# A change to a kernel

A Trainium2 kernel in raw Bass. Each change is traced through the code before it is run; then its result is given, and at the end why.

## The inputs

From the reference program:

~~~python
D_MODEL = 1024
BATCH = 1
SEQ = 256
DEPTH = 2
N_MIXERS = 2
N_POOL_GROUPS = 4
POOL_GROUP = D_MODEL // N_POOL_GROUPS
POOL_WINDOWS = (2, 4, 8, 16)
N_HEADS = 16
QK_NOPE = 64
QK_ROPE = 32
V_HEAD = 64
Q_LORA = D_MODEL // 4
KV_LORA = D_MODEL // 8
ROPE_THETA = 10000.0
D_FF = 11 * D_MODEL // 4
Q_BLOCK = 128
EPS = 1e-6
N_MOD = 9
N_POOL_LAYERS = (DEPTH + 1) // 2
N_MLA_LAYERS = DEPTH // 2
ATTN_SCALE = (QK_NOPE + QK_ROPE) ** -0.5
DEPTH_2 = 1
N_HEADS_A = 8
N_KV_HEADS_A = 2
HEAD_DIM_A = 64
IDX_HEADS = 8
IDX_DIM = 64
TOPK_MAX = 256
CONV_CH = 512
CONV_WIDTH = 31
N_MEM = 256
MEM_HEADS = 4
MEM_HEAD_DIM = 128
N_BRANCHES = 3
N_GROUPS = 4
EXPERTS_PER_GROUP = 8
N_EXPERTS = N_GROUPS * EXPERTS_PER_GROUP
TOP_K_INNER = 2
D_FF_EXPERT = 256
IN_COLS = sum(SPLIT_SIZES)
_drawn_inputs = setup_inputs
def setup_inputs(seed=0):
    out = dict(first_inputs(seed))
    for name, value in second_inputs(seed + 1).items():
        if name != "x":
            out[name + "_2"] = value
    return out
def setup_inputs(seed=0):
    import zlib
    import numpy as np
    out = dict(_drawn_inputs(seed))
    spreads = {}
    factors = {'pool_b': 2.883,
     'mla_q_norm': 4.269,
     'g_mix_2': 3.305,
     'b_gate_2': 8.0,
     'g_qa_2': 8.0,
     'g_ka_2': 8.0,
     'g_idx_k_2': 5.437,
     'conv_b_2': 8.0,
     'ln_g_2': 15.05,
     'ln_b_2': 37.712,
     'g_mem_2': 8.0,
     'g_qm_2': 8.0,
     'g_km_2': 8.0,
     'b_rg_2': 64.0,
     'b_re_2': 58.167,
     'g_ffn_2': 7.681}
    for name, (base, spread) in spreads.items():
        noise = np.random.default_rng([zlib.crc32(name.encode()), seed]).standard_normal(out[name].shape)
        drawn = base * np.exp(spread * noise) if base else spread * noise
        out[name] = __import__('jax').numpy.asarray(drawn.astype(out[name].dtype))
    for name, factor in factors.items():
        out[name] = (out[name] * factor).astype(out[name].dtype)
    return out
~~~

## The kernel

This version passes the check below. Parts that the changes do not touch are left out, as marked.

~~~python
from contextlib import ExitStack
import numpy as np
import concourse.bass as bass
from concourse import mybir
F32 = mybir.dt.float32
F32R = mybir.dt.float32r
I32 = mybir.dt.int32
AF = mybir.ActivationFunctionType
ALU = mybir.AluOpType
AX_X = mybir.AxisListType.X
P = 128
T = 2
S = 256
D = 1024
KD = D // P
# ... lines 16 to 47 left out
    def put(self, *name):
        self.n += 1
        if name:
            self.same(*name)
        return 1
# ... lines 53 to 67 left out
class Engine:
# ... lines 69 to 72 left out
        self.later, self.rate, self.after = Later(), 1.5, None
        self.holder = {}
    def wait_ge(self, sem, value):
        if value > self.top.get(sem.name, 0):
            self.e.wait_ge(sem, value)
            self.top[sem.name] = value
    def own(self):
        self.wait_ge(self.sem, self.values.n)
    def frees(self, bank, sem, values, *name):
        self.holder[bank] = (sem, values, name)
    def take(self, bank):
        if bank in self.holder:
            sem, values, name = self.holder[bank]
            self.wait_ge(sem, values(*name))
# ... lines 87 to 93 left out
    def add(self, step, name=None):
# ... lines 95 to 184 left out
def build(nc, I, out_ap):
    ctx = ExitStack()
    with ctx:
# ... lines 188 to 191 left out
        pe_done, act_done, dve_done = sem("pe_done"), sem("act_done"), sem("dve_done")
        tp, ta, tv = Values(), Values(), Values()
        PS = ctx.enter_context(nc.psum_tensor("banks", [P, 8, 512], F32))
        PB = [PS[:, i, :] for i in range(8)]
# ... lines 196 to 198 left out
        ident = sb("ident", [P, P])
        x = sb("x", [P, T, D])
        hh = sb("hh", [P, KD, S], F32R)
        hl = sb("hl", [P, KD, S], F32R)
# ... lines 203 to 213 left out
        cc = sb("cc", [P, 48])
        sc = sb("sc", [P, KD])
        st = sb("st", [P, 280])
        flag = st[:, 276:278].bitcast(I32)
# ... lines 218 to 224 left out
        lh = lambda k, t: hh[:, k, t * P:(t + 1) * P]
        ll = lambda k, t: hl[:, k, t * P:(t + 1) * P]
# ... lines 227 to 230 left out
        class Arena:
            def __init__(self, at=0):
                self.at = at
            def __call__(self, *shape):
                n = int(np.prod(shape))
                a = AR[:, self.at:self.at + n]
                self.at += n
                assert self.at <= ARENA, self.at
                if len(shape) == 2:
                    a = a.rearrange("p (a b) -> p a b", b=shape[1])
                elif len(shape) == 3:
                    a = a.rearrange("p (a b c) -> p a b c", b=shape[1], c=shape[2])
                return a
        xn = Arena()(T, D)
# ... lines 245 to 249 left out
        ada_raw = [AR[:, XN_END + 1024 + n * CHUNK:XN_END + 1024 + (n + 1) * CHUNK].rearrange("p (k n) -> p k n", n=512)
                   for n in range(NADA)]
        acc = [AR[:, XN_END + 7168 + n * 512:XN_END + 7680 + n * 512] for n in range(2)]
# ... lines 253 to 259 stand in the diff
            NSMALL += n_rows
        def col(nm, k):
            return cc[:, where[nm] + k:where[nm] + k + 1]
        A = Arena(XN_END)
# ... lines 264 to 270 left out
        A = Arena(XN_END)
# ... lines 272 to 281 left out
        pT4 = [G[0][:, 0:512], G[0][:, 512:1024]]
        krv = kr.rearrange("p t (h d) -> p t h d", d=96)
        qrv = qr.rearrange("p t (h d) -> p t h d", d=96)
# ... lines 285 to 290 stand in the diff
        gqm = A(2, 128)
        rp32 = A(2, T, 32)
        cw = A(4, CONVW)
# ... lines 294 to 306 left out
        KMv = KM.rearrange("p t (h d) -> p t h d", d=P)
        cwr = om[0:CONVW, 0, :]
        dg = [v[:, t, h * P:(h + 1) * P] for v in (mask, score) for t in range(T) for h in range(2)]
# ... lines 310 to 320 stand in the diff
        selT = [A(264) for _ in range(2)]
        ysb = A(D)
        xo = A(T, D)
        gx = xn
# ... lines 325 to 366 left out
        def split_high(act, upto):
            while may_split(act, upto):
# ... lines 369 to 374 left out
                act.e.activation(uh[r][:, 0:w], raw[m % NRAW][:, h * w:(h + 1) * w], AF.Copy).then_inc(
                    act_done, ta.put("hi", u))
                act.split_at += 1
        def split_low(dve, upto):
            while may_split(dve, upto):
# ... lines 380 to 383 left out
                dve.e.tensor_tensor(ul[r][:, 0:w], raw[m % NRAW][:, h * w:(h + 1) * w], uh[r][:, 0:w].bitcast(F32),
                                    ALU.subtract).then_inc(dve_done, tv.put("lo", u))
# ... lines 386 to 412 left out
        def linear(pe, key, K, lhi, llo, ready, banks, first=True, last=True, mid=None, tiles=T, done=None):
# ... lines 414 to 443 left out
        def loaded(name):
            if name not in L:
                L[name] = sem(f"load_{name}")
            return L[name]
        def keep_busy(pe, b, n):
            pe.take(b)
            pe.wait_ge(loaded("ident"), 16)
            pe.wait_ge(loaded("sum4"), 16)
            for _ in range(n):
                pe.e.matmul(PB[b][:, 0:P], ident[:, :], sum4[:, :], start=True, stop=True)
# ... lines 454 to 458 left out
        def ada_parts_pe(pe, a, b):
# ... lines 460 to 462 left out
            pe.wait_ge(loaded("ident"), 16)
            pe.wait_ge(loaded("ada_b"), 16)
# ... lines 465 to 481 left out
        def ada_copy_act(act, a, b, buf):
            act.wait_ge(pe_done, tp("ada_p", a))
            act.own()
            act.e.activation(buf, PB[b], AF.Copy).then_inc(act_done, ta.put("ada_c", a))
        def ada_total_pe(pe, a, b, buf):
            pe.wait_ge(act_done, ta("ada_c", a))
            pe.wait_ge(loaded("sum4"), 16)
# ... lines 489 to 491 left out
        def ada_end_dve(dve, a, b):
# ... lines 493 to 495 left out
            if kind == 2:
                g = G[s % 3][:, half * 512:half * 512 + 512]
                dve.wait_ge(loaded(f"G{s}"), 16)
# ... lines 499 to 504 left out
            dve.e.tensor_tensor(d, PB[b].rearrange("p (a b) -> p a b", b=P),
                                ident[:, :].unsqueeze(1).to_broadcast([P, 4, P]), ALU.mult).then_inc(
# ... lines 507 to 533 left out
        def ada_sums_dve(dve, a):
# ... lines 535 to 553 left out
            dve.wait_ge(loaded("ident"), 16)
            dve.wait_ge(loaded("ada_b"), 16)
# ... lines 556 to 591 left out
        def rstd_act(act, q, c):
            act.wait_ge(dve_done, tv("v", q))
            act.e.activation(st[:, 160:160 + c], st[:, 128:128 + c], AF.Sqrt).then_inc(act_done, ta.put("root", q))
# ... lines 595 to 602 left out
        def diag_dve(dve, q):
# ... lines 604 to 606 left out
            for t in range(T):
                dve.e.tensor_scalar(dgx[t], ident[:, :], st[:, 6 + t:7 + t], None, ALU.mult).then_inc(
                    dve_done, tv.put("dg", q, t))
        def turn_pe(pe, q, K, src, ready, bk=(4, 5, 6, 7), diag=False, last=("tl",), by=None):
            ready()
            pe.wait_ge(loaded("ident"), 16)
            for g in range(K // 2):
                b = bk[g % 4]
                pe.take(b)
                for k in range(2):
                    for t in range(T):
                        o = PB[b][:, k * S + t * P:k * S + (t + 1) * P]
                        if diag:
                            mm = pe.e.matmul(o, src(t, 2 * g + k), dgx[t], start=True, stop=True)
                        else:
                            mm = pe.e.transpose(o, src(t, 2 * g + k), ident[:, :])
                mm.then_inc(pe_done, tp.put("T", q, g))
                sem_, values = by or (dve_done, tv)
                pe.frees(b, sem_, values, last[0], q, g)
        def bank_parts(b, n=2):
            return PB[b][:, 0:n * S].rearrange("p (k n) -> p k n", n=S)
        def full_parts(g):
            return full[:, g % 2, :].rearrange("p (k n) -> p k n", n=S)
        def plain_act(act, q, K, dst, bk=(4, 5, 6, 7)):
            for g in range(K // 2):
                act.wait_ge(pe_done, tp("T", q, g))
                act.e.activation(dst[:, 2 * g:2 * g + 2, :], bank_parts(bk[g % 4]), AF.Copy).then_inc(
                    act_done, ta.put("th", q, g))
        def plain_dve(dve, q, K, dst_h, dst_l, bk=(4, 5, 6, 7)):
            for g in range(K // 2):
                dve.wait_ge(act_done, ta("th", q, g))
                dve.e.tensor_tensor(dst_l[:, 2 * g:2 * g + 2, :], bank_parts(bk[g % 4]),
                                    dst_h[:, 2 * g:2 * g + 2, :].bitcast(F32), ALU.subtract).then_inc(
                    dve_done, tv.put("tl", q, g))
        def scaled_act(act, q, K, dst):
            for g in range(K // 2):
                act.wait_ge(dve_done, tv("tf", q, g))
                act.e.activation(dst[:, 2 * g:2 * g + 2, :], full_parts(g), AF.Copy).then_inc(
                    act_done, ta.put("th", q, g))
                split_high(act, act.unit_at + g + 1)
        def low_dve(dve, q, g, dst_h, dst_l):
            dve.wait_ge(act_done, ta("th", q, g))
            dve.e.tensor_tensor(dst_l[:, 2 * g:2 * g + 2, :], full_parts(g), dst_h[:, 2 * g:2 * g + 2, :].bitcast(F32),
                                ALU.subtract).then_inc(dve_done, tv.put("tl", q, g))
# ... lines 651 to 663 left out
        def parts_ready(pe, q):
            return lambda k: pe.wait_ge(dve_done, tv("tl", q, k // 2))
# ... lines 666 to 686 left out
        def post_act(act, s, *name):
            act.wait_ge(loaded("sum4"), 16)
            act.e.activation(st[:, 258:259], sum4[:, 0:1], AF.Sqrt).then_inc(act_done, ta.put())
# ... lines 690 to 712 left out
        def ffn_pe(pe, q, nb, up, down, ready, between, tail=None):
            def spread(b):
                pe.wait_ge(dve_done, tv("ug", q, b, 1))
                pe.take(6)
                for f in range(2):
                    for t in range(T):
                        mm = pe.e.transpose(PB[6][:, f * S + t * P:f * S + (t + 1) * P],
                                            ug[b % 2][:, t, f * P:(f + 1) * P], ident[:, :])
                mm.then_inc(pe_done, tp.put("gT", q, b))
                pe.frees(6, dve_done, tv, "gl", q, b)
            def outp(b):
                n = b % 2
                linear(pe, down(b), 2, lambda k, t: gT_h[n][:, k, t * P:(t + 1) * P],
                       lambda k, t: gT_l[n][:, k, t * P:(t + 1) * P],
                       lambda k: pe.wait_ge(dve_done, tv("gl", q, b)), YB, first=(b == 0), last=(b == nb - 1),
                       done=("out", q, b))
            for b in range(nb):
                linear(pe, up(b), KD, lh, ll, ready, [[AB[0]], [AB[1]]],
                       mid=(lambda b=b: spread(b - 1)) if b else None, done=("h", q, b))
                for t in range(T):
                    pe.frees(AB[t], dve_done, tv, "ug", q, b, t)
                if b:
                    outp(b - 1)
                between(b)
            spread(nb - 1)
            if tail is not None:
                tail()
            outp(nb - 1)
        def ffn_act(act, q, nb, up, down, between, tail=None):
            def spread(b):
# ... lines 743 to 745 left out
                act.e.activation(gT_h[b % 2][:, :, :], PB[6][:, :].rearrange("p (a b) -> p a b", b=S),
                                 AF.Copy).then_inc(act_done, ta.put("gh", q, b))
# ... lines 748 to 762 left out
        def ffn_dve(dve, q, nb, up, down, between, combine=False, tail=None):
            def spread(b):
                n = b % 2
                dve.wait_ge(act_done, ta("gh", q, b))
                dve.e.tensor_tensor(gT_l[n][:, :, :], PB[6][:, :].rearrange("p (a b) -> p a b", b=S),
                                    gT_h[n][:, :, :].bitcast(F32), ALU.subtract).then_inc(
# ... lines 769 to 792 left out
        def nothing(b):
# ... lines 794 to 836 left out
        def start_pe(pe):
            pe.wait_ge(loaded("ident"), 16)
            pe.wait_ge(loaded("c"), 16)
            pe.e.transpose(PB[7][:, 0:8], stk0, ident[0:8, 0:8]).then_inc(pe_done, tp.put("cT"))
            pe.wait_ge(loaded("norm_g"), 16)
            pe.e.transpose(PB[6][:, 0:96], stk1, ident[0:96, 0:96]).then_inc(pe_done, tp.put("ngT"))
# ... lines 843 to 847 left out
            pe.wait_ge(loaded("small"), 16 * len(SMALL))
            pe.e.transpose(PB[7][:, 0:NSMALL], stk2[0:NSMALL, :], ident[0:NSMALL, 0:NSMALL]).then_inc(
                pe_done, tp.put("smallT"))
            pe.frees(7, dve_done, tv, "cc")
        def start_act(act):
            act.wait_ge(pe_done, tp("cT"))
            act.e.activation(sc[:, :], PB[7][:, 0:8], AF.Silu).then_inc(act_done, ta.put("sc"))
            diag_act(act, 0, lambda t: act.wait_ge(loaded(f"x{t}"), 16), junk=x_junk)
# ... lines 856 to 859 left out
        def start_dve(dve):
            dve.wait_ge(pe_done, tp("ngT"))
            dve.e.tensor_copy(ngc[:, :], PB[6][:, 0:96]).then_inc(dve_done, tv.put("ngc"))
            dve.wait_ge(loaded("ident"), 16)
# ... lines 864 to 869 left out
            dve.e.tensor_copy(cc[:, 0:NSMALL], PB[7][:, 0:NSMALL]).then_inc(dve_done, tv.put("cc"))
            dve.e.memset(ones[:, :], 1.0).then_inc(dve_done, tv.put("ones"))
        mem_junk = spare_wide
        def mem_norm_act(act):
            yield 0.5
            act.wait_ge(loaded("mem"), 16)
# ... lines 876 to 882 left out
        def mem_norm_dve(dve):
# ... lines 884 to 888 left out
            for t in range(T):
                yield 0.7
                dve.own()
                dve.e.tensor_scalar(mrow[:, t, :], mrow[:, t, :], st[:, 10 + t:11 + t], None, ALU.mult).then_inc(
# ... lines 893 to 904 left out
        def kv_pe(pe):
            ready = parts_ready(pe, "mem")
            linear(pe, ("kv",), KD, lh, ll, ready, [[4], [5]], done=("k",))
            turn_pe(pe, 1, KD, lambda t, k: x[:, t, k * P:(k + 1) * P], lambda: pe.wait_ge(dve_done, tv("dg", 1, 1)),
# ... lines 909 to 913 left out
        def kv_act(act):
# ... lines 915 to 919 left out
            for t in range(T):
                act.e.activation(KM[:, t, :], PB[4 + t], AF.Copy).then_inc(act_done, ta.put("k", t))
            units_act(act, ("kv",), KD)
            act.wait_ge(pe_done, tp("v"))
            for t in range(T):
                act.e.activation(VM[:, t, :], PB[6 + t], AF.Copy).then_inc(act_done, ta.put("v", t))
# ... lines 926 to 963 left out
        def pool_dve(dve):
# ... lines 965 to 975 left out
            dve.wait_ge(loaded("pool"), 48)
            for g in range(4):
# ... lines 978 to 992 left out
                dve.e.tensor_tensor(z, z, hp[:, 2 * g:2 * g + 2, 8:264], ALU.subtract).then_inc(
# ... lines 994 to 1085 left out
        def heads_act(act, A):
            q, hd = A.q, A.hd
            for h in range(A.nh + 3):
                yield A.weight
                if h < A.nh:
# ... lines 1091 to 1093 left out
                    act.e.activation(qk[h % 2][0:hd, :], PB[6][0:hd, :], AF.Copy).then_inc(act_done, ta.put("qk", q, h))
# ... lines 1095 to 1106 left out
                if 2 <= h <= A.nh + 1:
# ... lines 1108 to 1111 left out
                    act.e.activation(A.pT[k % 2], PB[7][:, :], AF.Copy).then_inc(act_done, ta.put("pT", q, k))
            yield 1.2
        def heads_dve(dve, A, extra=None):
# ... lines 1115 to 1139 left out
            for t in range(T):
                for hb in range((A.nh * vd + 511) // 512):
                    dve.e.tensor_tensor(
                        A.o_row(t)[:, hb * n0:(hb + 1) * n0, :], PB[YB[t][hb]].rearrange("p (h d) -> p h d", d=vd),
                        rv[:, hb * n0:(hb + 1) * n0, t:t + 1].to_broadcast([P, n0, vd]), ALU.mult).then_inc(
# ... lines 1145 to 1150 left out
        def xn_part(t, k):
            return xn[:, t, k * P:(k + 1) * P]
        def mla_pe(pe):
# ... lines 1154 to 1205 left out
            turn_pe(pe, "mo", KD, xn_part, lambda: pe.wait_ge(dve_done, tv("o", "mla", 1, 1)))
# ... lines 1207 to 1211 left out
        def mla_act(act):
# ... lines 1213 to 1238 left out
            for t in range(T):
                for c in (0, 2):
                    act.wait_ge(pe_done, tp("q", t, c))
                    act.e.activation(qr[:, t, c * 512:(c + 1) * 512], PB[QB[t][c]], AF.Copy).then_inc(
# ... lines 1243 to 1250 left out
        def mla_dve(dve):
# ... lines 1252 to 1274 left out
            dve.wait_ge(loaded("rope16"), 16)
            for t in range(T):
# ... lines 1277 to 1279 left out
                dve.e.tensor_copy(krv[:, t, :, 64:96], lat[:, t, 384:416].unsqueeze(1).to_broadcast([P, 16, 32])).then_inc(
# ... lines 1281 to 1330 left out
        def norm_dve(dve, q, ready):
# ... lines 1332 to 1343 left out
            for t in range(T):
# ... lines 1345 to 1348 left out
                for a, n, g in gains:
                    yield n * hd * 1.1e-3
                    dve.wait_ge(loaded("gains"), 16 * 5)
                    dve.own()
                    dve.e.tensor_tensor(v(t)[:, a:a + n, :], v(t)[:, a:a + n, :], g.to_broadcast([P, n, hd]),
                                        ALU.mult).then_inc(dve_done, tv.put("normed", q, t, a))
        def rope_steps_dve(dve, key, a, n, ready):
            for t in range(T):
                yield n * 0.22
                dve.wait_ge(loaded("rope32"), 16)
# ... lines 1359 to 1390 left out
        def index_act(act):
            def turned(h):
# ... lines 1393 to 1395 left out
                act.e.activation(pr6[0][0:64, 0:S] if h < 0 else qk[h % 2][0:64, 0:S], PB[6][0:64, 0:S],
                                 AF.Copy).then_inc(act_done, ta.put("ix", h))
# ... lines 1398 to 1415 left out
        def index_dve(dve):
# ... lines 1417 to 1432 left out
            dve.wait_ge(loaded("cap"), 16)
# ... lines 1434 to 1469 left out
        def taps_act(act, taps, n):
            for i, (k, j) in taps.some(n):
# ... lines 1472 to 1474 left out
                act.e.activation(dg[i % 8], ident[:, :], AF.Copy, scale=cw[:, k, j:j + 1]).then_inc(
# ... lines 1476 to 1485 left out
        def gates_pe(pe, g, c):
            j = 2 * g + c
            pe.wait_ge(loaded("b_gate"), 16)
# ... lines 1489 to 1520 left out
        def mix_pe(pe):
            keep_busy(pe, AB[1], 32)
            turn_pe(pe, "mix", KD, lambda t, k: x[:, t, k * P:(k + 1) * P], lambda: pe.wait_ge(dve_done, tv("dg", "mix", 1)),
                    diag=True, last=("tf",))
            def conv_turn():
                pe.wait_ge(loaded("conv_w"), 16)
# ... lines 1527 to 1561 left out
            turn_pe(pe, "oa", 4, om_part, lambda: pe.wait_ge(dve_done, tv("o", "qa", 1, 0)))
            pe.later.add(norm_idle("qm"))
            pe.later.add(norm_idle("km"))
            pe.later.add(heads_pe(pe, QMEM, lambda: pe.wait_ge(dve_done, tv("normed", "km", 1, 0))), "qm")
# ... lines 1566 to 1572 left out
            turn_pe(pe, "om", 4, om_part, lambda: pe.wait_ge(dve_done, tv("o", "qm", 1, 0)))
# ... lines 1574 to 1586 left out
            turn_pe(pe, "ln", 4, om_part, lambda: pe.wait_ge(dve_done, tv("ln", 1)), last=("lnf",), by=(act_done, ta))
# ... lines 1588 to 1594 left out
        def mix_act(act):
            diag_act(act, "mix", lambda t: act.wait_ge(dve_done, tv("x", 5, t)))
            scaled_act(act, "mix", KD, hh)
            def conv_turned():
                for k0, b in ((0, 5), (2, 6)):
                    act.wait_ge(pe_done, tp("uT", k0))
                    act.wait_ge(dve_done, tv("u0"))
                    act.e.activation(uT[:, k0:k0 + 2, 30:286], bank_parts(b), AF.Copy).then_inc(
                        act_done, ta.put("uT", k0))
            for n in range(len(PROJ)):
                units_act(act, ("pj",), KD, mid=conv_turned if n == 3 else None)
                act.wait_ge(pe_done, tp("pj", n))
                for t in range(T):
# ... lines 1608 to 1612 left out
                    elif n == 2:
                        act.e.activation(QK[:, t, 10, :], src[:, 0:64], AF.Copy).then_inc(act_done, ta.put())
# ... lines 1615 to 1619 left out
                    elif n == 5:
                        act.e.activation(QK[:, t, 8:10, :], f64(src[:, 0:128]), AF.Copy).then_inc(act_done, ta.put())
# ... lines 1622 to 1655 left out
            for g in range(2):
                act.wait_ge(pe_done, tp("T", "ln", g))
                for k in range(2):
                    act.e.activation(full_parts(g)[:, k, :], bank_parts(4 + g)[:, k, :], AF.Silu,
                                     bias=col("ln_b_2", 2 * g + k), scale=col("ln_g_2", 2 * g + k)).then_inc(
# ... lines 1661 to 1663 left out
                act.e.activation(bh[:, 2 * g:2 * g + 2, :], full_parts(g), AF.Copy).then_inc(
# ... lines 1665 to 1668 left out
        def mix_dve(dve):
# ... lines 1670 to 1697 left out
            plain_dve(dve, "oa", 4, bh, bl)
# ... lines 1699 to 1707 left out
            plain_dve(dve, "om", 4, bh, bl)
# ... lines 1709 to 1712 left out
            for t in range(T):
                s6, s2 = st[:, 20 + 8 * t:26 + 8 * t], st[:, 40 + 2 * t:42 + 2 * t]
# ... lines 1715 to 1718 left out
                dve.e.tensor_copy(st[:, 50 + t:51 + t], s2[:, 1:2]).then_inc(dve_done, tv.put())
            rstd_dve(dve, "ln", st[:, 52:54], st[:, 50:52], 1)
            dve.own()
            for t in range(T):
                dve.e.tensor_scalar(om[:, t, :], PB[6 + t], st[:, 40 + 2 * t:41 + 2 * t], st[:, 52 + t:53 + t],
                                    ALU.subtract, ALU.mult).then_inc(dve_done, tv.put("ln", t))
            for g in range(2):
                low_dve(dve, "ln", g, bh, bl)
# ... lines 1727 to 1732 stand in the diff
        half = lambda a, i: a[:, :, :].rearrange("p k n -> p (k n)")[:, i * D:(i + 1) * D].rearrange("p (k n) -> p k n", n=P)
        GH, GL = [half(hh, i) for i in range(2)], [half(hl, i) for i in range(2)]
        upart = [ug[i][:, 0, :] for i in range(2)]
        one_ = lambda i: sm_[:, :, i]
        gmx, gs, tmp1, dv, ez, w1, w2, rk = (one_(i) for i in (0, 1, 2, 3, 12, 13, 14, 15))
        oh, ge = sm_[:, :, 4:8], sm_[:, :, 8:12]
        ein, o1, o2, e2, v8 = (sm_[:, :, i:i + 8] for i in (16, 24, 32, 40, 48))
        pe_ = sm_[:, :, 64:96]
        cnt = PB[3][:, 0:12]
        TAIL = (7, 4, 5, 6)
        def wide(v, n):
            return v.unsqueeze(2).to_broadcast([P, T, n])
        def first_of(dve, dst, v, mx, n):
# ... lines 1746 to 1748 left out
            dve.e.tensor_tensor(dst, dst, tie[:, 8 - n:8].unsqueeze(1).to_broadcast([P, T, n]), ALU.mult).then_inc(
                dve_done, tv.put())
            dve.own()
# ... lines 1752 to 1783 stand in the diff
                pe.e.matmul(cnt[:, 4 * t:4 * t + 4], tri[:, 0, :], oh[:, t, :], start=True, stop=(t == 0))
            pe.e.matmul(cnt[:, 4:8], tri[:, 1, :], oh[:, 0, :], start=False, stop=True)
            for t in range(T):
# ... lines 1787 to 1827 stand in the diff
            first_of(dve, oh, gl, gmx, 4)
            tv.same("oh")
            dve.own()
            dve.e.tensor_tensor(ge, gl, wide(gmx, 4), ALU.subtract).then_inc(dve_done, tv.put("ge"))
            p4 = pe_.rearrange("p t (g e) -> p t g e", e=8)
            for t in range(T):
                dve.e.tensor_tensor(p4[:, t, :, :], lg[:, t, 4:36].rearrange("p (g e) -> p g e", e=8),
                                    oh[:, t, :].unsqueeze(2).to_broadcast([P, 4, 8]), ALU.mult).then_inc(
                    dve_done, tv.put())
# ... lines 1837 to 1842 stand in the diff
            dve.e.tensor_tensor(c4, cnt[:, 0:8].rearrange("p (t g) -> p t g", g=4), oh, ALU.mult).then_inc(
# ... lines 1844 to 1854 stand in the diff
                dve.e.max(v8[:, t, :], ein[:, t, :]).then_inc(dve_done, tv.put())
            first_of(dve, o1, ein, v8[:, :, 0], 8)
# ... lines 1857 to 1859 left out
            dve.e.tensor_tensor(dv, v8[:, :, 1], v8[:, :, 0], ALU.subtract).then_inc(dve_done, tv.put("dv"))
# ... lines 1861 to 1878 left out
            for t in range(T):
                dve.e.tensor_tensor(comb[:, t, :].rearrange("p (g e) -> p g e", e=8),
                                    o1[:, t, :].unsqueeze(1).to_broadcast([P, 4, 8]),
                                    oh[:, t, :].unsqueeze(2).to_broadcast([P, 4, 8]), ALU.mult).then_inc(
                    dve_done, tv.put("comb", t))
        def sel_dve(dve, g):
            if g >= 2:
                dve.wait_ge(pe_done, tp("gather", g - 2, 1))
                dve.wait_ge(pe_done, tp("back", g - 2))
            dve.own()
            for t in range(T):
                dve.e.tensor_scalar(sel[g % 2][:, t, :], iota, sm_[:, t, 15:16], sm_[:, t, 4 + g:5 + g], ALU.is_equal,
                                    ALU.mult).then_inc(dve_done, tv.put("sel", g, t))
        def back_pe(pe, g, b=7):
            pe.wait_ge(dve_done, tv("sel", g, 1))
            pe.wait_ge(dve_done, tv("comb", 1))
            pe.take(b)
            for t in range(T):
                pe.e.transpose(PB[b][:, t * P:(t + 1) * P], sel[g % 2][:, t, :], ident[:, :])
            for t in range(T):
                mm = pe.e.matmul(PB[b][:, 256:264], sel[g % 2][:, t, :], comb[:, t, g * 8:g * 8 + 8],
                                 start=(t == 0), stop=(t == 1))
            mm.then_inc(pe_done, tp.put("back", g))
            pe.frees(b, act_done, ta, "back", g)
        def back_act(act, g, b=7):
            act.wait_ge(pe_done, tp("back", g))
            if g >= 2:
                act.wait_ge(pe_done, tp("scatter", g - 2, 1, 1))
                act.wait_ge(dve_done, tv("ue", 8 * g - 9))
            act.e.activation(selT[g % 2], PB[b][:, 0:264], AF.Copy).then_inc(act_done, ta.put("back", g))
# ... lines 1909 to 1917 left out
        def gathered_act(act, g, q, b=7):
# ... lines 1919 to 1921 left out
            act.e.activation(GH[g % 2][:, 4 * q:4 * q + 4, :], PB[b].rearrange("p (k n) -> p k n", n=P),
                             AF.Copy).then_inc(act_done, ta.put("high", g, q))
        def gathered_dve(dve, g, q, b=7):
            dve.wait_ge(act_done, ta("high", g, q))
            dve.e.tensor_tensor(GL[g % 2][:, 4 * q:4 * q + 4, :], PB[b].rearrange("p (k n) -> p k n", n=P),
                                GH[g % 2][:, 4 * q:4 * q + 4, :].bitcast(F32), ALU.subtract).then_inc(
# ... lines 1928 to 1959 left out
        def y_act(act, g):
# ... lines 1961 to 1964 left out
            act.e.activation(ysb, PS[:, bk:bk + 2, :].rearrange("p a b -> p (a b)"), AF.Copy).then_inc(
# ... lines 1966 to 1983 left out
        def experts_pe(pe):
            def spread(b):
                i = b % 2
                pe.wait_ge(dve_done, tv("ue", b))
                pe.take(6)
                for f in range(2):
                    mm = pe.e.transpose(PB[6][:, f * P:(f + 1) * P], upart[i][:, f * P:(f + 1) * P], ident[:, :])
                mm.then_inc(pe_done, tp.put("ueT", b))
                pe.frees(6, dve_done, tv, "uel", b)
            def outp(b):
# ... lines 1994 to 1998 left out
                if b % 8 == 7:
                    for c in range(2):
                        pe.frees(bk + c, act_done, ta, "ysb", g)
# ... lines 2002 to 2004 left out
            for b in range(32):
# ... lines 2006 to 2011 left out
                       lambda k: pe.wait_ge(dve_done, tv("low", g, k // 4)), [[AB[i]]],
                       mid=(lambda: spread(b - 1)) if b else None, tiles=1, done=("up", b))
# ... lines 2014 to 2019 stand in the diff
            for t in range(T):
                for h in range(2):
                    scatter_pe(pe, 3, t, h, TAIL[2 * t + h])
        def experts_act(act):
            def spread(b):
# ... lines 2025 to 2027 left out
                act.e.activation(gT_h[b % 2][:, :, 0:P], PB[6][:, 0:256].rearrange("p (a b) -> p a b", b=P),
                                 AF.Copy).then_inc(act_done, ta.put("ueh", b))
# ... lines 2030 to 2034 left out
            for b in range(32):
# ... lines 2036 to 2042 left out
                if b >= 2:
                    act.wait_ge(dve_done, tv("ue", b - 2))
# ... lines 2045 to 2050 stand in the diff
            y_act(act, 3)
        def experts_dve(dve):
            def spread(b):
# ... lines 2054 to 2056 left out
                dve.e.tensor_tensor(gT_l[i][:, :, 0:P], PB[6][:, 0:256].rearrange("p (a b) -> p a b", b=P),
                                    H.bitcast(F32), ALU.subtract).then_inc(dve_done, tv.put("uel", b))
# ... lines 2059 to 2085 left out
        def mu_key(b):
            return ("mu", b)
        def md_key(b):
            return ("md", b)
        def dense_start(eng):
            eng.wait_ge(pe_done, tp("scatter", 3, 1, 1))
            eng.wait_ge(act_done, ta("ysb", 3))
            eng.wait_ge(dve_done, tv("xo", 3, 1, 1))
# ... lines 2094 to 2109 stand in the diff
                dve.e.tensor_tensor(x[:, t, :], x[:, t, :], ypsum2(t), ALU.add).then_inc(
                    dve_done, tv.put("x", "dense", t))
        def too_many(eng):
# ... lines 2113 to 2133 left out
        def scalar(e):
            act = Engine(e, act_done, ta, main_units)
            act.e.dma_start(stk1, I["norm_g"].rearrange("i m (k p) -> (i m k) p", p=P)).then_inc(loaded("norm_g"), 16)
            for t in range(T):
                act.e.dma_start(x[:, t, :], I["x"][0, t * P:(t + 1) * P, :]).then_inc(loaded(f"x{t}"), 16)
# ... lines 2139 to 2178 left out
        def gpsimd(e):
            pool = Engine(e, None, None, 0)
            def load(name, dst, src):
                pool.e.dma_start(dst, src).then_inc(loaded(name), 16)
            def gate_norm(s):
                load(f"G{s}", G[s % 3], I["norm_g"][s // 3, 2 * (s % 3) + 1:2 * (s % 3) + 2, :].to_broadcast([P, D]))
            for nm, rows in SMALL:
                load("small", stk2[where[nm]:where[nm] + rows, :], I[nm].rearrange("a (k p) -> (a k) p", p=P))
# ... lines 2187 to 2194 left out
            pool.wait_ge(dve_done, tv("cc"))
# ... lines 2196 to 2200 left out
            load("pool", rc, I["rc_c"].rearrange("g n -> (g n)").unsqueeze(0).to_broadcast([P, 4 * S])
                 .rearrange("p (g n) -> p g n", n=S))
            load("pool", pbb[0:1, :], I["pool_b"].rearrange("a g n -> a (g n)"))
            load("pool", psb, I["pool_scale"].to_broadcast([P, D]))
# ... lines 2205 to 2216 left out
            for i, nm in enumerate(("g_qa_2", "g_ka_2", "g_idx_k_2")):
                load("gains", gqk[:, i:i + 1, :], I[nm].unsqueeze(0).to_broadcast([P, 1, 64]))
            for i, nm in enumerate(("g_qm_2", "g_km_2")):
                load("gains", gqm[:, i, :], I[nm].to_broadcast([P, 128]))
# ... lines 2221 to 2223 left out
            pool.wait_ge(pe_done, tp("T", "mix", 3))
            load("conv_w", cwr, I["conv_w_2"][0].rearrange("j a n -> j (a n)"))
            pool.wait_ge(pe_done, tp("ht"))
# ... lines 2227 to 2233 stand in the diff
            load("moe", rbias[:, 4:36], I["b_re_2"].to_broadcast([P, 32]))
            load("moe", tie, I["tie_c"].to_broadcast([P, 8]))
            load("moe", tri, I["tri_c"].rearrange("p (a b) -> p a b", b=P))
            load("moe", iota, I["iota_c"].to_broadcast([P, P]))
        def sync(e):
            sp = Engine(e, None, None, 0)
            sp.e.dma_start(stk0, I["c"].rearrange("a (k p) -> (a k) p", p=P)).then_inc(loaded("c"), 16)
            sp.e.dma_start(ident[:, :], I["ident_c"]).then_inc(loaded("ident"), 16)
            sp.e.dma_start(adab[0:36, :], I["ada_b"].rearrange("i (j n) -> (i j) n", n=512)).then_inc(loaded("ada_b"), 16)
            sp.e.dma_start(sum4[:, :], I["sum4_c"]).then_inc(loaded("sum4"), 16)
            stream(sp, 0, main_chunks)
            for t in range(T):
                sp.wait_ge(dve_done, tv("xo", 3, t, 1))
                sp.e.dma_start(out_ap[0, t * P:(t + 1) * P, :], xo[:, t, :]).then_inc(loaded("out"), 16)
            sp.wait_ge(loaded("out"), 32)
            with sp.e.If(too_many(sp)):
                dense_start(sp)
                stream(sp, main_chunks, len(chunks))
                for t in range(T):
                    sp.wait_ge(dve_done, tv("x", "dense", t))
                    sp.e.dma_start(out_ap[0, t * P:(t + 1) * P, :], x[:, t, :]).then_inc(loaded("out"), 16)
                sp.wait_ge(loaded("out"), 64)
# ... lines 2256 to 2265 left out
_INS = ["x", "c", "ada_w", "ada_b", "norm_g", "ffn_w_in", "ffn_w_out", "pool_w", "pool_b", "pool_scale",
        "mla_w_in", "mla_q_norm", "mla_kv_norm", "mla_w_uq", "mla_w_uk", "mla_w_uv", "mla_w_o", "mem_2",
        "g_mix_2", "w_in_2", "b_gate_2", "g_qa_2", "g_ka_2", "g_idx_k_2", "conv_w_2", "conv_b_2", "ln_g_2",
        "ln_b_2", "g_mem_2", "w_mem_kv_2", "g_qm_2", "g_km_2", "w_br_a_2", "w_br_b_2", "w_br_m_2", "w_o_2",
        "g_ffn_2", "w_rg_2", "b_rg_2", "w_re_2", "b_re_2", "w_up_2", "w_down_2"]
# ... lines 2271 to 2308 left out
~~~

## The check

Each version is built for the chip and then run in the instruction-level simulator with its race detector on. The run must end, and the outputs must be finite and agree with the reference within bounds. A version can fail by a data race, a semaphore race, a deadlock, NaN or inf, wrong values, a read of memory that it has not written, or a refusal by the build. The simulator fills memory that was never written with NaN and refuses most reads of bytes that still belong to an earlier tile.

## Change 1, to the kernel above

~~~diff
--- before.py
+++ after.py
@@ -253,7 +253,7 @@
         wide_bufs = [flat2(ug[0][:, :, :]), flat2(ug[1][:, :, :]), flat2(sg[:, :, :])]
         stk0, stk1, stk2 = G[2][0:8, 256:384], G[2][0:96, 0:128], G[2][0:48, 128:256]
         SMALL = (("mla_q_norm", 2), ("mla_kv_norm", 1), ("g_mix_2", 8), ("conv_b_2", 4),
-                 ("ln_g_2", 4), ("ln_b_2", 4), ("g_mem_2", 8))
+                 ("ln_g_2", 4), ("ln_b_2", 4), ("g_mem_2", 8), ("g_ffn_2", 8))
         where, NSMALL = {}, 0
         for nm, n_rows in SMALL:
             where[nm] = NSMALL
@@ -285,6 +285,7 @@
         A = Arena(XN_END)
         QK = A(T, 19, 64)
         V = A(T, 128)
+        QM_AT = A.at
         QM = A(T, 4, 128)
         wi = A(T, 8)
         gqk = A(3, 64)
@@ -310,11 +311,12 @@
         grow = ht
         A = Arena(XN_END)
         hf = A(KD, S)
+        lg = A(T, 36)
+        sm_ = A(T, 128)
+        A = Arena(QM_AT)
         wr = A(KD, 36)
         rbias = A(36)
         tie = A(8)
-        lg = A(T, 36)
-        sm_ = A(T, 128)
         tri = A(2, P)
         iota = A(P)
         sel = [A(T, P) for _ in range(2)]
@@ -1727,6 +1729,10 @@
             branch_dve(dve, 1)
             plain_dve(dve, "ga", KD, hh, hl)
             units_dve(dve, ("wo",), KD)
+            dve.wait_ge(loaded("moe"), 16 * 7)
+            g0 = where["g_ffn_2"]
+            dve.e.tensor_tensor(wr, wr, cc[:, g0:g0 + KD].unsqueeze(2).to_broadcast([P, KD, 36]), ALU.mult).then_inc(
+                dve_done, tv.put("wr"))
             dve.wait_ge(pe_done, tp("wo"))
             for t in range(T):
                 dve.e.tensor_tensor(x[:, t, :], x[:, t, :], ypsum2(t), ALU.add).then_inc(dve_done, tv.put("x", 6, t))
@@ -1752,32 +1758,38 @@
             dve.e.tensor_reduce(tmp1, dst, AX_X, ALU.max).then_inc(dve_done, tv.put())
             dve.own()
             dve.e.tensor_tensor(dst, dst, wide(tmp1, n), ALU.is_equal).then_inc(dve_done, tv.put())
+        def hf_part(t, q):
+            return hf[:, 4 * q:4 * q + 4, t * P:(t + 1) * P]
+        def hf_bank(t, q):
+            return PB[4 + 2 * t + q].rearrange("p (k n) -> p k n", n=P)
         def route_pe(pe):
-            keep_busy(pe, 7, 32)
-            pe.wait_ge(dve_done, tv("gx", 1))
-            for g in range(4):
-                b = 4 + g
-                pe.take(b)
-                for k in range(2):
-                    for t in range(T):
-                        mm = pe.e.transpose(PB[b][:, k * S + t * P:k * S + (t + 1) * P], xn_part(t, 2 * g + k), ident[:, :])
-                mm.then_inc(pe_done, tp.put("T", "hf", g))
-                if g % 2:
-                    pe.frees(b, dve_done, tv, "hf", g)
-                else:
-                    pe.frees(b, act_done, ta, "hf", g)
-            pe.wait_ge(loaded("moe"), 16 * 7)
+            keep_busy(pe, 7, 10)
+            for t in range(T):
+                pe.wait_ge(dve_done, tv("x", 6, t))
+                for q in range(2):
+                    b = 4 + 2 * t + q
+                    pe.take(b)
+                    for k in range(4):
+                        mm = pe.e.transpose(PB[b][:, k * P:(k + 1) * P], x[:, t, (4 * q + k) * P:(4 * q + k + 1) * P],
+                                            ident[:, :])
+                    mm.then_inc(pe_done, tp.put("T", "hf", t, q))
+                    if (t, q) == (0, 1):
+                        pe.frees(b, act_done, ta, "hf", t, q)
+                    else:
+                        pe.frees(b, dve_done, tv, "hf", t, q)
             pe.take(2)
+            pe.wait_ge(dve_done, tv("wr"))
             for t in range(T):
                 for k in range(KD):
-                    if k % 4 == 2:
-                        pe.wait_ge(dve_done, tv("hf", k // 2))
+                    if (t, k) == (0, 4):
+                        pe.wait_ge(act_done, ta("hf", 0, 1))
                     elif k % 4 == 0:
-                        pe.wait_ge(act_done, ta("hf", k // 2))
+                        pe.wait_ge(dve_done, tv("hf", t, k // 4))
                     mm = pe.e.matmul(PB[2][:, t * 36:t * 36 + 36], hf[:, k, t * P:(t + 1) * P], wr[:, k, :],
                                      start=(k == 0), stop=(k == KD - 1))
-            mm.then_inc(pe_done, tp.put("logits"))
-            pe.frees(2, dve_done, tv, "lg")
+                mm.then_inc(pe_done, tp.put("logits", t))
+            pe.frees(2, dve_done, tv, "lg", 1)
+            keep_busy(pe, 0, 10)
             pe.take(3)
             pe.wait_ge(dve_done, tv("oh"))
             for t in range(T):
@@ -1787,41 +1799,39 @@
                 mm = pe.e.matmul(cnt[:, 8:12], tri[:, 1, :], oh[:, t, :], start=(t == 0), stop=(t == 1))
             mm.then_inc(pe_done, tp.put("cnt"))
             pe.frees(3, dve_done, tv, "flag")
+            keep_busy(pe, 0, 10)
             gather_pe(pe, 0, 0, 4)
             gather_pe(pe, 0, 1, 5)
-            keep_busy(pe, 6, 18)
-            back_pe(pe, 0)
         def route_act(act):
             for t in range(T):
                 act.wait_ge(dve_done, tv("x", 6, t))
                 squares_act(act, st[:, 4 + t:5 + t], x[:, t, :], "xsq", "moe", t)
+                if t == 0:
+                    act.wait_ge(pe_done, tp("T", "hf", 0, 1))
+                    act.e.activation(hf_part(0, 1), hf_bank(0, 1), AF.Copy).then_inc(act_done, ta.put("hf", 0, 1))
             rstd_act(act, ("diag", "moe"), T)
-            for g in (0, 2):
-                act.wait_ge(pe_done, tp("T", "hf", g))
-                act.e.activation(hf[:, 2 * g:2 * g + 2, :], bank_parts(4 + g), AF.Copy).then_inc(
-                    act_done, ta.put("hf", g))
             act.wait_ge(dve_done, tv("ge"))
             act.e.activation(ge, ge, AF.Exp).then_inc(act_done, ta.put("ge"))
             gathered_act(act, 0, 0, 4)
             gathered_act(act, 0, 1, 5)
             act.wait_ge(dve_done, tv("dv"))
             act.e.activation(ez, dv, AF.Exp).then_inc(act_done, ta.put("ez"))
-            back_act(act, 0)
         def route_dve(dve):
+            for t, q in ((0, 0), (1, 0), (1, 1)):
+                dve.wait_ge(pe_done, tp("T", "hf", t, q))
+                dve.e.tensor_copy(hf_part(t, q), hf_bank(t, q)).then_inc(dve_done, tv.put("hf", t, q))
             dve.wait_ge(act_done, ta("xsq", "moe", 1))
             rstd_dve(dve, ("diag", "moe"), st[:, 6:8], st[:, 4:6], D)
             dve.own()
             dve.wait_ge(loaded("g_ffn"), 16)
-            for t in range(T):
+            def normed(t):
                 dve.e.scalar_tensor_tensor(gx[:, t, :], x[:, t, :], st[:, 6 + t:7 + t], grow, ALU.mult,
                                            ALU.mult).then_inc(dve_done, tv.put("gx", t))
-            for g in (1, 3):
-                dve.wait_ge(pe_done, tp("T", "hf", g))
-                dve.e.tensor_copy(hf[:, 2 * g:2 * g + 2, :], bank_parts(4 + g)).then_inc(dve_done, tv.put("hf", g))
-            dve.wait_ge(loaded("moe"), 16 * 7)
-            dve.wait_ge(pe_done, tp("logits"))
-            dve.e.tensor_tensor(lg, PB[2][:, 0:72].rearrange("p (t n) -> p t n", n=36),
-                                rbias.unsqueeze(1).to_broadcast([P, T, 36]), ALU.add).then_inc(dve_done, tv.put("lg"))
+            normed(0)
+            for t in range(T):
+                dve.wait_ge(pe_done, tp("logits", t))
+                dve.e.scalar_tensor_tensor(lg[:, t, :], PB[2][:, t * 36:t * 36 + 36], st[:, 6 + t:7 + t], rbias, ALU.mult,
+                                           ALU.add).then_inc(dve_done, tv.put("lg", t))
             gl = lg[:, :, 0:4]
             dve.own()
             dve.e.tensor_reduce(gmx, gl, AX_X, ALU.max).then_inc(dve_done, tv.put())
@@ -1837,6 +1847,7 @@
             dve.own()
             dve.e.tensor_reduce(ein, pe_.rearrange("p t (g e) -> p t e g", e=8), AX_X, ALU.add).then_inc(
                 dve_done, tv.put())
+            normed(1)
             c4 = sm_[:, :, 56:60]
             dve.wait_ge(pe_done, tp("cnt"))
             dve.own()
@@ -1844,11 +1855,11 @@
                 dve_done, tv.put())
             dve.own()
             dve.e.tensor_reduce(rk, c4, AX_X, ALU.add).then_inc(dve_done, tv.put())
+            sel_dve(dve, 0)
             dve.e.tensor_reduce(sm_[:, 0, 60:61], cnt[:, 8:12], AX_X, ALU.max).then_inc(dve_done, tv.put())
             dve.own()
             dve.e.tensor_scalar(flag[:, 0:1], sm_[:, 0, 60:61], 128.5, None, ALU.is_gt).then_inc(
                 dve_done, tv.put("flag"))
-            sel_dve(dve, 0)
             gathered_dve(dve, 0, 0, 4)
             gathered_dve(dve, 0, 1, 5)
             for t in range(T):
@@ -2014,6 +2025,8 @@
                 pe.frees(AB[i], dve_done, tv, "ue", b)
                 if b:
                     outp(b - 1)
+                else:
+                    back_pe(pe, 0)
             spread(31)
             outp(31)
             pe.later.flush()
@@ -2045,6 +2058,8 @@
                 act.e.activation(sg[:, i, :], PB[AB[i]][:, 0:256], AF.Silu).then_inc(act_done, ta.put("se", b))
                 if b:
                     outp(b - 1)
+                else:
+                    back_act(act, 0)
             spread(31)
             outp(31)
             act.later.flush()
@@ -2094,16 +2109,15 @@
             eng.end, eng.rate = len(units), 1.5
         def dense_pe(pe):
             dense_start(pe)
-            ffn_pe(pe, "dense", 32, mu_key, md_key, lambda k: pe.wait_ge(dve_done, tv("dense")), nothing)
+            turn_pe(pe, "dense", KD, xn_part, lambda: pe.wait_ge(dve_done, tv("gx", 1)))
+            ffn_pe(pe, "dense", 32, mu_key, md_key, parts_ready(pe, "dense"), nothing)
         def dense_act(act):
             dense_start(act)
-            act.e.activation(hh[:, :, :], hf, AF.Copy).then_inc(act_done, ta.put("dense"))
+            plain_act(act, "dense", KD, hh)
             ffn_act(act, "dense", 32, mu_key, md_key, nothing)
         def dense_dve(dve):
             dense_start(dve)
-            dve.wait_ge(act_done, ta("dense"))
-            dve.e.tensor_tensor(hl[:, :, :], hf, hh[:, :, :].bitcast(F32), ALU.subtract).then_inc(
-                dve_done, tv.put("dense"))
+            plain_dve(dve, "dense", KD, hh, hl)
             ffn_dve(dve, "dense", 32, mu_key, md_key, nothing, combine=True)
             dve.wait_ge(pe_done, tp("out", "dense", 31))
             for t in range(T):
@@ -2227,7 +2241,6 @@
             pool.wait_ge(act_done, ta("ht"))
             pool.wait_ge(dve_done, tv("ht"))
             load("g_ffn", grow, I["g_ffn_2"].to_broadcast([P, D]))
-            pool.wait_ge(dve_done, tv("x", 6, 1))
             load("moe", wr[:, :, 0:4], I["w_rg_2"][0].rearrange("(k p) n -> p k n", p=P))
             load("moe", wr[:, :, 4:36], I["w_re_2"][0].rearrange("(k p) n -> p k n", p=P))
             load("moe", rbias[:, 0:4], I["b_rg_2"].to_broadcast([P, 4]))
~~~

### Trace

1. The hunks, in order.
- `SMALL` gains `("g_ffn_2", 8)`: touches `where`, `NSMALL`, `stk2`, `cc`, the "small" loads.
- `QM_AT = A.at` marks the arena at `QM`.
- `lg` and `sm_` follow `hf`; `wr`, `rbias`, `tie`, `tri`, `iota`, `sel` and the rest start at `QM_AT`.
- `mix_dve` waits "moe" 112 and multiplies `wr` by the gain columns, putting "wr".
- `hf_part` and `hf_bank` are new; `route_pe` transposes raw `x` per t into banks 4+2t+q, computes logits per t in bank 2, and uses bank 0 for its two later `keep_busy` calls.
- `route_act` copies `hf_part(0, 1)`; `route_dve` copies the other three, applies rstd in `lg[t]`, and delays `normed(1)`.
- `sel_dve(0)` moves ahead of the flag.
- `back_pe(0)` and `back_act(0)` move into the experts loop at b=0.
- The dense path transposes `gx` again through `turn_pe`, `plain_act`, `plain_dve`.
- The gpsimd wait on `tv("x", 6, 1)` before the moe loads goes.

2. Small rows: 2+1+8+4+4+4+8 = 31, now 39. `stk2` is `G[2][0:48, ...]` and `cc` has 48 columns, so both hold 39. The wait is `16 * len(SMALL)` = 128, and the load loop issues one DMA per entry, eight in all. `g_ffn_2` as (1, 1024) gives 8 rows of 128. The transpose and copy both use `NSMALL`. Counts agree.

3. Arena, taking XN_END = T*D = 2048. QK takes 2432 (to 4480), V 256 (to 4736), so `QM_AT` = 4736. `hf` ends at 4096, `lg` at 4168, `sm_` at 4424, below 4736. From 4736: `wr` 5024, `rbias` 5060, `tie` 5068, `tri` 5324, `iota` 5452, `sel` 5964, `selT` 6492, `ysb` 7516, `xo` 9564. The `acc` slices already reach XN_END+8192 = 10240. This fits within space already sliced.

4. Do the early moe DMAs overwrite a live buffer? They cover 4736 to 5452, inside `QM` (4736 to 5760). They follow `pool.wait_ge` on "ht" of PE, ACT and DVE. The lines that put "ht" are left out. The ln step reads `PB[6 + t]` after `plain_dve(dve, "om", ...)`, and the heads use banks 6 and 7, so the matmuls feeding ln have to follow the qm heads on PE. PE matmuls complete in order, so the last `QM` read precedes that signal if "ht" names those matmuls. No printed line contradicts it.

5. Does DVE hang on "moe"? Seven loads give 112, all issued after the "ht" waits; none depends on `x` 6 any more. `cc` was written at the start with many waits since. `wr` [P,8,36] times the [P,8,1] broadcast is in place, element for element, and PE waits `tv("wr")` before using it. Sound.

6. Values: logits = rstd * sum(x * g * w) + bias, which equals the former normalised product. `lg` is read from one PSUM input, with `st[:, 6 + t]` as pointer scalar and `rbias` in SBUF, legal for VectorE. The scalar is covered by `dve.own()` after `rstd_dve`.

7. `x` and the transposes, t=0: PE waits `tv("x", 6, 0)`, then takes banks 4 and 5. Meanwhile DVE may be executing `x[1] += ypsum2(1)`. Which banks is that? `ypsum2` and `YB` are left out. `ffn_pe` uses bank 6 for spread, `AB` for up and `YB` for output, and the dense update reads `ypsum2`; whether banks 4 and 5 are among them for t=1 is only a guess. The old code waited `tv("gx", 1)`, which covered both residual adds; the new wait covers only t=0. Whether `pe.take(4)` covers the other depends on a `frees` after wo in lines left out. `ffn_pe`, printed whole, registers none for its `YB` banks. This stays open as a possible race.

8. Bank 2, the logits. PE, t=0: eight matmuls into `PB[2][:, 0:36]`, then `tp.put("logits", 0)`. It goes straight on to t=1: eight matmuls into `PB[2][:, 36:72]`. These wait only on `tv("hf", 1, 0)` and `tv("hf", 1, 1)`. DVE, t=0: `dve.wait_ge(pe_done, tp("logits", 0))`, then reads `PB[2][:, 0:36]`. Does anything keep the t=1 matmuls away from that read? DVE's earlier waits are "T hf", `xsq`, the root and the g_ffn load; none carries PE's t=1 progress. PE's t=1 matmuls wait for nothing after `lg` 0; `pe.frees(2, ..., "lg", 1)` comes after them. So a PE write and a VectorE read of bank 2, all four quadrants, are unordered. The Trainium skill's PSUM page says two engines in one bank × quadrant at once raise a collision even at disjoint columns, and asks for a guard by bank. The rstd chain and `normed(0)` give PE time, but no semaphore. The old code read both halves after one `logits` signal.

9. The start flag of t=1 clears the bank's bits, not t=0's finished data, so the sums themselves stay right.

10. The removed `gx` 1 wait on PE: `gather_pe` reads `gx` and `sel`. `normed(1)` precedes `sel_dve(dve, 0)` on DVE, so a wait for "sel" 0 has a later count and covers it. `gather_pe`'s body is left out, but it formerly ran before `back_pe` and needed that signal. `grow` is read by `normed(1)` before `sel` is written.

11. Moved back: `sel[0]` is rewritten at g=2 only after `tp("back", 0)`. PE places `back_pe(0)` at b=0 where ACT places `back_act(0)`. Interleaving with deferred gathers through bank 7 is in left-out lines; no cycle shows. `sel_dve` before the flag: its `own()` covers `rk`; the flag still has its `own()`.

12. Dense: `gx` remains in `xn`; `turn_pe` puts "T", `plain_act` "th", `plain_dve` "tl", and `parts_ready` waits "tl" for k // 2. The names match. `dense_start` waits for the last scatter, `ysb` and `xo`, so `hh` and `hl` are free.

13. Forecast: space, counts, values and dense path hold. The leading fault is a race, possible first at banks 4 and 5 against `x` 6 1 (rests on hidden lines), and on printed lines at bank 2, where the t=1 logits and the read of `lg` 0 lack an order. A detector that judges only overlapping bytes or actual timing could let the latter pass, so the outcome is not certain.

Verdict before the run: it fails with a data race (chance of passing: 42 in 100).

### Result

The version failed with a data race.

~~~text
PsumBankConflict: PSUM bank conflict (core 0): DVE READ(banks) and the earlier PE WRITE(banks) both use PSUM bank 2, partitions 0-31, and nothing orders them: the earlier instruction is PE instruction #5636 and engine DVE is only synchronized with PE instructions through #5628.
Prior Instruction I-6244 :  PE Matmult out=[dt.float32@banks_set+1060:[[4096, 128], [1, 36]]] in=[dt.float32@arena_set+4988:[[11332, 128], [1, 36]], dt.float32@arena_set+3968:[[11332, 128], [1, 128]]] start_tensor_calc=False stop_tensor_calc=True tile_size=(128, 128) tile_position=(0, 0)  update:S[pe_done]++1
Current Instruction I-16192 : DVE TensorScalarPtr wait:S[pe_done]>=719 out=[dt.float32@arena_set+4096:[[11332, 128], [1, 36]]] in=[dt.float32@banks_set+1024:[[4096, 128], [1, 36]], dt.float32@st_set+6:[[280, 128], [1, 1]], dt.float32@arena_set+5024:[[11332, 128], [1, 36]]] op0=AluOpType.mult reverse0=False op1=AluOpType.add reverse1=False apply_transpose=False is_tensor_scalar_addr=False is_scalar_tensor_tensor=True is_tensor_tensor_scan=False negate_second_output=False  update:S[dve_done]++1
~~~

## Trying a fix

Step 8 found it: #5628 is the last t=0 logits matmul; I-6244, #5636, eight later, ends t=1 at column 1060, while I-16192 reads bank 2 from 1024. The t=0 read must also wait for `logits` 1, which avoids claiming another bank.

~~~diff
--- before.py
+++ after.py
@@ -1830,5 +1830,5 @@
             normed(0)
             for t in range(T):
-                dve.wait_ge(pe_done, tp("logits", t))
+                dve.wait_ge(pe_done, tp("logits", T - 1))
                 dve.e.scalar_tensor_tensor(lg[:, t, :], PB[2][:, t * 36:t * 36 + 36], st[:, 6 + t:7 + t], rbias, ALU.mult,
                                            ALU.add).then_inc(dve_done, tv.put("lg", t))
~~~

Both reads of bank 2 now follow its last logits matmul, and the next PE use of bank 2 is still held by `lg` 1. No cycle arises: the t=1 matmuls need only `hf` copies that DVE issued earlier. Counts and space do not change. The remaining risk is a fault hidden behind this one, chiefly `back_pe` taking bank 7 inside the experts loop beside deferred work in left-out lines, or the moved buffers, so passing is likely but not sure. Chance of passing: 76 in 100.

The patched version passed the check.

The run confirms that `tp("logits", T - 1)` orders both reads of bank 2; the patched version was not run on a chip. It cures the fault and gives up reading t=0 while PE works on t=1. A separate bank would also serve, so "must" is too strong. "Need only `hf` copies that DVE issued earlier" is false: the t=1 matmuls also follow `tv("wr")` and `ta("hf", 0, 1)`. That `lg` 1 holds bank 2's next use rests on left-out lines.

## Why change 1 failed

The deciding rule is that two engines on one PSUM bank × quadrant need an order, whatever the columns, as the message applies it and the Trainium skill's PSUM page states it. Before the change, one `logits` signal after both t protected the read. If the accesses overlap in time on a chip, the page gives `PSUM_COLLISION`, status 1004 and mostly wrong data for the reader.

The trace in hindsight. The forecast was right, and step 8 decided it. The recounts of steps 2, 3 and 5 hold: 39 rows, `wr` at 4736, `rbias` at 5024, arena use to 9564, seven moe loads for 112.

Step 7 guessed at `YB` and `ypsum2`, which are left out. The patched version keeps the transposes and their waits, and the simulator reported no conflict at banks 4 and 5, which settles that doubt for the simulator only. Step 13 named that guess as possibly first; the run reported bank 2. It also doubted that disjoint bytes would be caught, and the message removes that doubt. Steps 4, 10 and 11 rested partly on left-out lines; the patched version keeps what they examined and passed, though no run tested those hunks alone.

To carry over. When one completion signal on a PSUM bank is split into one per part so a reader can start early, check that the producer's later parts go to another bank or to other quadrants of it, or are ordered against the read; disjoint columns do not separate TensorE writes from a VectorE read.
